# A change to a kernel

A Trainium2 kernel in raw Bass. Each change is traced through the code before it is run; then its result is given, and at the end why.

## The inputs

From the reference program:

~~~python
D_MODEL = 1024
BATCH = 1
SEQ = 512
DEPTH = 1
POOL_WINDOWS = (2, 4, 8, 16)
POOL_WIDTH = D_MODEL // 2
POOL_GROUP = POOL_WIDTH // len(POOL_WINDOWS)
HEAD_DIM = 64
N_HEADS = (D_MODEL // 2) // HEAD_DIM
N_KV_HEADS = 2
ATTN_WIDTH = N_HEADS * HEAD_DIM
KV_WIDTH = N_KV_HEADS * HEAD_DIM
WINDOW = 128
BLOCK = 128
ROPE_THETA = 500000.0
ROT_DIM = HEAD_DIM // 4
MIX_WIDTH = POOL_WIDTH + ATTN_WIDTH
IN_WIDTH = POOL_WIDTH + ATTN_WIDTH + 2 * KV_WIDTH
D_FF = 2816
EPS = 1e-6
NEG_INF = -1e30
NSA_HEADS = 8
NSA_KV_GROUPS = 2
NSA_GROUP = NSA_HEADS // NSA_KV_GROUPS
NSA_WIDTH = NSA_HEADS * HEAD_DIM
NSA_KV_WIDTH = NSA_KV_GROUPS * HEAD_DIM
CMP_BLOCK = 32
CMP_STRIDE = 16
CMP_SPAN = CMP_BLOCK // CMP_STRIDE
CMP_HIDDEN = 256
SLC_BLOCK = 64
SLC_RATIO = SLC_BLOCK // CMP_STRIDE
SLC_TOPK = 16
OVERLAP_W = (1, 2, 2, 2, 1)
WINDOW_2 = 512
WIN_QBLOCK = 128
REL_BUCKETS = 32
REL_MAX_DIST = 128
RWKV_HEADS = 8
RWKV_WIDTH = RWKV_HEADS * HEAD_DIM
LORA_W = 64
LORA_A = 64
def setup_inputs(seed=0):
    out = dict(first_inputs(seed))
    for name, value in second_inputs(seed + 1).items():
        if name != "x":
            out[name + "_2"] = value
    return out
def setup_inputs(seed=0):
    import zlib
    import numpy as np
    out = dict(_drawn_inputs(seed))
    spreads = {}
    factors = {'sinks': 6.346,
     'ffn2_post': 3.291,
     'q_norm_g_2': 8.0,
     'k_norm_g_2': 8.0,
     'cmp_pe_k_2': 8.0,
     'cmp_pe_v_2': 5.617,
     'rwkv_w2_2': 7.624,
     'rwkv_a0_2': 7.147,
     'rwkv_k_k_2': 24.587,
     'rwkv_k_a_2': 4.198,
     'rwkv_ln_g_2': 3.003,
     'rwkv_ln_b_2': 52.203,
     'conv_b_2': 8.0,
     'rel_bias_2': 7.447}
    for name, (base, spread) in spreads.items():
        noise = np.random.default_rng([zlib.crc32(name.encode()), seed]).standard_normal(out[name].shape)
        drawn = base * np.exp(spread * noise) if base else spread * noise
        out[name] = jnp.asarray(drawn.astype(out[name].dtype))
    for name, factor in factors.items():
        out[name] = (out[name] * factor).astype(out[name].dtype)
    return out
~~~

## The kernel

This version passes the check below. Parts that the changes do not touch are left out, as marked.

~~~python
import math
from contextlib import ExitStack
import concourse.bass as bass
from concourse import mybir
F32 = mybir.dt.float32
F32R = mybir.dt.float32r
I32 = mybir.dt.int32
ACT = mybir.ActivationFunctionType
ALU = mybir.AluOpType
AX_X = mybir.AxisListType.X
P = 128
S = 512
D = 1024
KD = D // P
NT = S // P
# ... lines 16 to 18 left out
NH = 8
HD = 64
C = 64
NCH = S // C
# ... lines 23 to 27 left out
RING = 4
# ... lines 29 to 33 left out
FIRST = {}
_n = 0
for _stage, _count in STREAM:
    FIRST[_stage] = _n
# ... lines 38 to 44 left out
COL = {}
# ... lines 46 to 54 left out
NUNIT = 2 * NT
NORMS = (("ffn1", KD), ("mix", KD), ("pool", 4), ("attn", 4), ("ffn2", KD), ("nsa", KD), ("conv", KD))
RSQRTS = (("ffn1_in", 1), ("ffn1_post", 1), ("mix_in", 1), ("pool_in", 1), ("attn_in", 1), ("wout_post", 1),
          ("ffn2_in", 1), ("ffn2_post", 1), ("nsa_in", 1), ("head", 7), ("kk", 4), ("gn", 4), ("conv_in", 1))
# ... lines 59 to 65 stand in the diff
    "pair_read": UPS + (("conv", KF),), "silu": UPS + (("conv", KF),), "a32": UPS + (("conv", 2 * KF),),
    "a_ready": UPS + (("conv", KF),), "sq": OUTS, "acc": OUTS, "y_read": OUTS, "scaled": OUTS,
    "acc_zero": tuple((tag, 1) for tag, _ in OUTS),
    "scores": (("swa", 2 * NUNIT), ("nsa", 10 * NUNIT)), "masked": (("swa", 4 * NUNIT), ("nsa", 10 * NUNIT)),
    "exp": (("swa", 4 * NUNIT), ("nsa", 12 * NUNIT)), "turned": (("swa", NUNIT), ("nsa", 0)),
    "out_read": (("swa", NUNIT), ("nsa", NUNIT)),
    "step": (("sinks", 1), ("angle", 10), ("sine", 1), ("rot", 12), ("win", 23), ("swa", 2 * NUNIT), ("cmp", 7),
             ("nsa_weight", 2 * NUNIT + 2), ("rw", 0)),
}
SHARED = {}
for _kind, _stages in FAMILIES.items():
    _n = 0
# ... lines 78 to 80 left out
def build(nc, x, positions, params, const, mix_const, w_pool, w_ffn1_gu, w_ffn1_down, w_in, w_out, w_ffn2_gu,
          w_ffn2_down, w_nsa, nsa_const, rel_bias, distance_code, cmp_pe, cmp_w1, cmp_w2,
          w_rwkv, rwkv_const, rwkv_w2a2, rwkv_g2, w_gates, w_merge, w_out_2, w_conv_up, w_conv_down, out):
    with ExitStack() as ctx:
        def sb(name, shape, dt=F32):
            return ctx.enter_context(nc.sbuf_tensor(name, shape, dt))
        sems = {}
        def sem(name):
            name = SHARED.get(name, (name, 0))[0]
            if name not in sems:
                sems[name] = ctx.enter_context(nc.semaphore(name))
            return sems[name]
        def nth(name, count):
            return sem(name), count + SHARED.get(name, (name, 0))[1]
        with ExitStack() as scope:
            xT = scope.enter_context(nc.sbuf_tensor("xT", [P, KD, S], F32))
# ... lines 97 to 105 left out
        ident, ones = cst[:, 0, :], cst[:, 1, :]
# ... lines 107 to 109 left out
        one = sb("one", [P, 1])
        sq = sb("sq", [P, 2, S])
        acc = sb("acc", [P, S])
        rstd = sb("rstd", [P, S])
        tmp = sb("tmp", [P, 2, S])
# ... lines 115 to 120 left out
        bank = [ctx.enter_context(nc.psum_tensor(f"bank{i}", [P, S], F32)) for i in range(8)]
        with ExitStack() as scope:
            h_hi = scope.enter_context(nc.sbuf_tensor("h_hi", [P, KD, S], F32R))
            h_lo = scope.enter_context(nc.sbuf_tensor("h_lo", [P, KD, S], F32R))
# ... lines 125 to 138 left out
        with ExitStack() as scope:
            x_tok = scope.enter_context(nc.sbuf_tensor("x_tok", [P, NT, D], F32))
        with ExitStack() as scope:
            def in_a(name, shape, dt=F32):
                return scope.enter_context(nc.sbuf_tensor(name, shape, dt))
            z = in_a("z", [P, 10, S])
            mixed = in_a("mixed", [P, KD, S])
            mcs = in_a("mcs", [P, 5 * P + 2 * P + 64])
            rot_of, dup_of = mcs[:, 0:P], [mcs[:, P * (1 + g):P * (2 + g)] for g in range(2)]
            dup_rot_of = [mcs[:, P * (3 + g):P * (4 + g)] for g in range(2)]
            band = mcs[:, 5 * P:7 * P]
            inv_count = mcs[:, 7 * P:7 * P + 64].rearrange("p (g t) -> p g t", g=4)
            wp = in_a("wp", [P, 4, P])
            pos = in_a("pos", [P, S], I32)
            ang = in_a("ang", [P, 3, S])
            cos_t, sin_t = in_a("cos_t", [P, S]), in_a("sin_t", [P, S])
            q_rot = in_a("q_rot", [P, 4, S])
            k_rot = in_a("k_rot", [P, 2, S])
# ... lines 157 to 163 stand in the diff
        with ExitStack() as scope:
            with ExitStack() as early:
                def in_e(name, shape, dt=F32):
                    return early.enter_context(nc.sbuf_tensor(name, shape, dt))
# ... lines 168 to 173 left out
            E = in_a("E", [P, 2, 8, S])
# ... lines 175 to 202 left out
        def param(name, k=0):
            return prm[:, COL[name] + k:COL[name] + k + 1]
        with ExitStack() as scope:
            pin = in_a("pin", [P, 14, S])
            yl = in_a("yl", [P, 4, S])
# ... lines 208 to 214 left out
        PREV, INV = SG, CUM
        gn_work = [sq[:, 0, :], sq[:, 1, :], tmp[:, 0, :], tmp[:, 1, :]]
# ... lines 217 to 227 stand in the diff
        bias_dram = nc.dram_tensor("bias_by_distance", (NH, 5 * P), F32)
        block = ctx.enter_context(nc.Block())
# ... lines 230 to 236 stand in the diff
                    sp.wait_ge(*nth("w_split", c - RING + 1))
                sp.dma_start(w_raw[:, s, 0:width], source).then_inc(sem(f"w_in{s}"), 16)
            def stream(c0, n, source, first=False):
                if first:
                    for u in range(RING):
# ... lines 242 to 259 left out
            sp.dma_start(mcs[:, :], mix_const).then_inc(sem("mix_const_in"), 16)
            sp.dma_start(pos[:, :], positions.partition_broadcast(P)).then_inc(sem("positions_in"), 16)
            sp.dma_start(wp[:, :, :], w_pool.rearrange("g c d -> c g d")).then_inc(sem("w_pool_in"), 16)
# ... lines 263 to 278 left out
            sp.dma_start(x_dram.ap(), xT[:, :, :].rearrange("p a b -> p (a b)")).then_inc(sem("x_out"), 16)
# ... lines 280 to 285 left out
            sp.wait_ge(*nth("oA_out", 16 * NT))
            for group in range(2):
                sp.wait_ge(*nth(f"fill_out{group}", 16 * sum(f // 4 % 2 == group for f in range(NFILL - LATE))))
            for i, (a, b) in enumerate(RW_GROUPS):
                c = RW_ORDER[a]
                to = pin[:, 12:14, :] if i == 0 else pin[:, c:12:4, :]
                sp.dma_start(to, fill_dram.ap()[:, a * S:b * S].rearrange("p (a b) -> p a b", b=S))\
                    .then_inc(sem(f"pin_in{i}"), 16)
            stream(FIRST["merge"], RING, whole(w_merge))
# ... lines 295 to 305 stand in the diff
            stream(FIRST["merge"] + RING, KD - RING, lambda c: whole(w_merge)(c + RING))
            stream(FIRST["w_out_2"], KD, whole(w_out_2))
            stream(FIRST["conv_up"], 2 * KF, whole(w_conv_up))
            stream_down(FIRST["conv_down"], w_conv_down)
            for n in range(NT):
# ... lines 311 to 313 left out
            sp.wait_ge(*nth("out_done", 16 * NT))
        @block.gpsimd
        def _(pool):
            def split(c, turn, s, width=CHUNK, first=False):
                pool.wait_ge(*nth(f"w_in{s}", (turn + 1) * 16))
                if not first:
                    pool.wait_ge(*nth("w_used", c - RING + 1))
                raw = w_raw[:, s, 0:width]
                nc.gpsimd.tensor_tensor(w_hi[:, s, 0:width], raw, one[:, 0:1].to_broadcast([P, width]), ALU.mult).then_inc(sem("w_rounded"), 1)
                pool.wait_ge(*nth("w_rounded", c + 1))
                nc.gpsimd.tensor_tensor(w_lo[:, s, 0:width], raw, w_hi[:, s, 0:width].bitcast(F32),
                                        ALU.subtract).then_inc(sem("w_split"), 1)
# ... lines 326 to 342 left out
            nc.gpsimd.memset(one[:, :], 1.0).then_inc(sem("one_set"), 1)
# ... lines 344 to 354 left out
            for m in range(4):
                for k in range(1, 6):
                    for half in range(2):
                        if k == 1:
                            pool.wait_ge(*nth("d_ready", 10 * m + half + 1))
                        else:
                            pool.wait_ge(*nth("level_x", 10 * m + 2 * (k - 2) + half + 1))
# ... lines 362 to 367 stand in the diff
            stream_down(FIRST["conv_down"])
        @block.tensor
        def _(pe):
            def chunk(c, s, k0, k1, rhs_hi, rhs_lo, dst, start, stop, each=None, w0=None):
                w0 = k0 if w0 is None else w0
                pe.wait_ge(*nth("w_split", c + 1))
                for k in range(k0, k1):
                    if each:
                        pe.wait_ge(*nth(each, k + 1))
                    hi = w_hi[:, s, (k - w0) * P:(k - w0 + 1) * P]
                    lo = w_lo[:, s, (k - w0) * P:(k - w0 + 1) * P]
                    nc.tensor.matmul(dst, hi, rhs_hi[:, k, :], start=start and k == k0, stop=False)
                    nc.tensor.matmul(dst, hi, rhs_lo[:, k, :], start=False, stop=False)
                    last = nc.tensor.matmul(dst, lo, rhs_hi[:, k, :], start=False, stop=stop and k == k1 - 1)
                return last
            def ffn_up(tag, c0):
                def body(i, first):
                    for u in range(2):
                        if not first:
                            pe.wait_ge(*nth(tag + "_pair_read", 2 * i + u - 1))
                        for v in range(2):
# ... lines 389 to 391 left out
                            last.then_inc(sem("w_used"), 1)
# ... lines 393 to 395 left out
            def ffn_down(tag, c0, read):
                pe.wait_ge(*nth(tag + "_a_ready", KF))
                def body(i, first):
                    for u in range(4):
                        if not first:
                            pe.wait_ge(*nth(read, 4 * i + u - 3))
                        for j, (a, b) in enumerate(DOWN_SPLIT):
                            v = 3 * u + j
                            last = chunk(12 * i + (c0 + v), (c0 + v) % RING, a, b, a_hi, a_lo, bank[4 + u][:, :],
                                         j == 0, j == 2)
# ... lines 406 to 415 stand in the diff
                    if wait is not None:
                        pe.wait_ge(*nth(read, wait))
                    chunk(c, (c0 + u) % RING, 0, KD, hi, lo, bank[4 + u % 4][:, :], True, True,
                          tag + "_h_ready" if first else None).then_inc(sem("w_used"), 1)
                for u in range(4):
                    tile(c0 + u, u, u == 0 and h_ready)
                with pe.Fori(1, n // 4) as i:
                    for u in range(4):
                        tile(i * 4 + (c0 + u), u, False, wait=i * 4 + (u - 3))
                for m in range(n - n % 4, n):
                    tile(c0 + m, m % 4, False, wait=m - 3)
# ... lines 427 to 439 left out
            def weigh_window(n, g, unit):
# ... lines 441 to 450 left out
                if unit:
                    pe.wait_ge(*nth("swa_out_read", unit))
                for h in range(4):
                    e, i = h % 2, h // 2
                    for b, j in enumerate(tiles):
                        last = nc.tensor.matmul(bank[6][64 * e:64 * e + 64, i * P:(i + 1) * P],
                                                v_tok[:, j, 64 * g:64 * g + 64], pT[:, b, h, :],
# ... lines 458 to 468 stand in the diff
            ffn_down("ffn1", FIRST["ffn1_down"], "ffn1_y_read")
# ... lines 470 to 500 stand in the diff
            attend_window(*units[0], 0)
# ... lines 502 to 513 stand in the diff
            ffn_up("ffn2", FIRST["ffn2_up"])
            ffn_down("ffn2", FIRST["ffn2_down"], "ffn2_y_read")
            pe.wait_ge(*nth("ffn2_acc", KD))
            nc.tensor.matmul(bank[0][:, :], ones, acc[:, :], start=True, stop=True).then_inc(sem("ffn2_post_sum"), 1)
            sum_squares("nsa", KD, "nsa_in_sq", "nsa_in_sq_used")
# ... lines 519 to 527 left out
            def fill(n=1):
                for f in range(filled[0], filled[0] + n):
# ... lines 530 to 533 left out
                    chunk(FIRST["rwkv"] + f, (FIRST["rwkv"] + f) % RING, 0, KD, h_hi, h_lo,
                          bank[fill_bank(f)][:, :], True, True).then_inc(sem("w_used"), 1)
# ... lines 536 to 713 left out
            for m in range(4):
# ... lines 715 to 776 left out
                for half in range(2):
# ... lines 778 to 781 left out
                    for u, (n, e) in enumerate(rounds[half]):
                        rows, at = slice(64 * e, 64 * e + 64), slice((u // 2) * P, (u // 2 + 1) * P)
# ... lines 784 to 792 left out
                        at = slice((u // 2) * HD, (u // 2 + 1) * HD)
# ... lines 794 to 806 left out
            for c in range(1, NCH):
# ... lines 808 to 810 left out
                at = slice(c * C, (c + 1) * C)
# ... lines 812 to 837 left out
            pe.wait_ge(*nth("gn_out", 4))
            pe.wait_ge(*nth("o_ready", KD))
            for m in range(KD):
# ... lines 841 to 844 left out
                chunk(c, c % RING, 4, 8, o_hi, o_lo, bank[b + 1][:, :], True, True, w0=0).then_inc(sem("w_used"), 1)
# ... lines 846 to 851 left out
            for n in range(NT):
                for h in range(2):
                    for k in range(4):
                        last = nc.tensor.transpose(bank[2 * n + h][:, k * P:(k + 1) * P],
                                                   xT[:, 4 * h + k, n * P:(n + 1) * P], ident)
# ... lines 857 to 876 stand in the diff
                        act.wait_ge(*nth("w_used", FIRST[tag + "_up"] + 4 * i + 2 * u + 1))
                        if not first:
                            act.wait_ge(*nth(tag + "_pair_read", 2 * i + u - 1))
                        nc.scalar.activation(tmp[:, u, :], bank[2 * u][:, :], ACT.Silu).then_inc(sem(tag + "_silu"), 1)
# ... lines 881 to 883 left out
            def copy_out(tag, c0, per, y):
                for m in range(KD):
                    act.wait_ge(*nth("w_used", c0 + per * (m + 1)))
                    if m >= 2:
                        act.wait_ge(*nth(tag + "_acc", m - 1))
                    nc.scalar.activation(sq[:, m % 2, :], bank[4 + m % 4][:, :], ACT.Square).then_inc(sem(tag + "_sq"), 1)
                    nc.scalar.activation(y[:, m, :], bank[4 + m % 4][:, :], ACT.Copy).then_inc(sem(tag + "_y_read"), 1)
# ... lines 891 to 894 left out
            inv_rms("ffn1_post", "ffn1_post_sum", 1)
            pre_norm("mix", "ffn1_x_ready")
            act.wait_ge(*nth("angle_step", 10))
# ... lines 898 to 908 stand in the diff
                width = (2 if n else 1) * P
                act.wait_ge(*nth("swa_masked", 4 * (unit + 1)))
                for h in range(4):
                    s = sc[:, unit % 2, h, 0:width]
                    nc.scalar.activation(s, s, ACT.Exp, bias=small[:, unit % 2, 0, h:h + 1], scale=-1.0,
# ... lines 914 to 917 left out
            def copies(n, g, unit):
                act.wait_ge(*nth("swa_turned", unit + 1))
                if unit:
                    act.wait_ge(*nth("swa_out", unit))
                for b in range(2 if n else 1):
                    last = nc.scalar.activation(pT[:, b, :, :].rearrange("p h t -> p (h t)"), bank[4 + b][:, :],
                                                ACT.Copy)
                last.then_inc(sem("swa_turned_read"), 1)
            def store_out(n, g, unit):
                act.wait_ge(*nth("swa_out", unit + 1))
                nc.scalar.activation(mixed[:, 4 + 2 * g:6 + 2 * g, n * P:(n + 1) * P],
                                     bank[6][:, 0:2 * P].rearrange("p (i t) -> p i t", i=2), ACT.Copy)\
# ... lines 930 to 941 stand in the diff
            pre_norm("ffn2", "wout_x_ready")
            ffn_up("ffn2")
            copy_out("ffn2", FIRST["ffn2_down"], 3, yT)
            inv_rms("ffn2_post", "ffn2_post_sum", 1)
            pre_norm("nsa", "ffn2_x_ready")
            for m in range(11):
                act.wait_ge(*nth("w_used", FIRST["nsa"] + m + 1))
                nc.scalar.activation(zn[:, m, :], bank[4 + m % 4][:, :], ACT.Copy).then_inc(sem("zn_read"), 1)
# ... lines 950 to 953 left out
            def fill_out(n=1):
                for f in range(filled[0], filled[0] + n):
                    act.wait_ge(*nth("w_used", FIRST["rwkv"] + f + 1))
# ... lines 957 to 967 left out
            def head_rms(i, width=S):
# ... lines 969 to 971 left out
                nc.scalar.activation(tmp[:, i % 2, 0:width], bank[i % 2][:, 0:width], ACT.Ln, bias=param("eps"),
                                     scale=1.0 / HD).then_inc(sem("head_ln"), 1)
# ... lines 974 to 1109 left out
            for m in range(4):
                act.wait_ge(*nth("gn_centred", m + 1))
                nc.scalar.activation(gn_work[m], yl[:, m, :], ACT.Square).then_inc(sem("gn_sq"), 1)
# ... lines 1113 to 1116 left out
            for m in range(4):
                act.wait_ge(*nth("gn_ln", m + 1))
                nc.scalar.activation(gn_work[m], gn_work[m], ACT.Exp, scale=-0.5).then_inc(sem("gn_rstd"), 1)
            pre_norm("conv", "conv_x_ready")
            with act.Fori(0, KF) as p:
                act.wait_ge(*nth("conv_pair_read", p + 1))
                nc.scalar.activation(sq[:, 0, :], tmp[:, 1, :], ACT.Silu).then_inc(sem("conv_silu"), 1)
        @block.vector
# ... lines 1125 to 1138 stand in the diff
                        p = 2 * i + u
                        dve.wait_ge(*nth(tag + "_silu", p + 1))
                        dve.wait_ge(*nth("w_used", FIRST[tag + "_up"] + 4 * i + 2 * u + 2))
                        hi, lo = (a[:, bass.ds(p, 1), :].rearrange("q a t -> q (a t)") for a in (a_hi, a_lo))
                        nc.vector.tensor_tensor(hi, tmp[:, u, :], bank[2 * u + 1][:, :], ALU.mult)\
# ... lines 1144 to 1173 left out
            sinks = prm[:, COL["sinks"]:COL["sinks"] + NH]
# ... lines 1175 to 1182 left out
            step = [0]
            def link(ins):
                step[0] += 1
                ins.then_inc(sem("angle_step"), 1)
                dve.wait_ge(*nth("angle_step", step[0]))
# ... lines 1188 to 1198 left out
            dve.wait_ge(*nth("sine", 2))
# ... lines 1200 to 1202 left out
            for i in range(6):
                dve.wait_ge(*nth("rot_done", i + 1))
                if i < 2:
                    b, r, to, factor = bank[2 * i][:, :], bank[2 * i + 1][:, :], k_rot[:, i, :], 1.0
                else:
                    b, to, factor = z[:, i, :], q_rot[:, i - 2, :], -0.125
                    r = bank[(i - 2) % 2 if i < 4 else i - 2][:, :]
                if i:
                    dve.wait_ge(*nth("rot_used", i))
                nc.vector.scalar_tensor_tensor(tmp[:, 0, :], b, factor, cos_t[:, :], ALU.mult, ALU.mult)\
                    .then_inc(sem("rot_step"), 1)
                nc.vector.scalar_tensor_tensor(tmp[:, 1, :], r, factor, sin_t[:, :], ALU.mult, ALU.mult)\
                    .then_inc(sem("rot_step"), 1)
                dve.wait_ge(*nth("rot_step", 2 * i + 2))
# ... lines 1217 to 1249 stand in the diff
            units = [(n, g) for n in range(NT) for g in range(2)]
            def mask(n, g, unit):
# ... lines 1252 to 1264 left out
                nc.vector.tensor_tensor(small[:, unit % 2, 2, :], small[:, unit % 2, 0, :], prm[:, c:c + 4],
                                        ALU.subtract).then_inc(sem("swa_sink_arg"), 1)
            def normalise(n, g, unit):
# ... lines 1268 to 1271 left out
                nc.vector.tensor_tensor(sm[:, 3, :], sm[:, 1, :], sm[:, 2, :], ALU.add).then_inc(sem("swa_step"), 1)
# ... lines 1273 to 1277 left out
                                            sm[:, 3, h:h + 1], None, ALU.mult).then_inc(sem("swa_probs"), 1)
            mask(*units[0], 0)
# ... lines 1280 to 1288 stand in the diff
            ffn_up("ffn2")
            sum_out("ffn2")
            post_norm("ffn2", "ffn2_post", 0.5, yT)
            pre_norm("nsa", "attn_norm", "nsa_h_ready")
# ... lines 1293 to 1312 left out
            for v in range(2):
                dve.wait_ge(*nth("nsa_read", 6))
                for half in range(2):
                    at = slice(8 * half, 8 * half + 8)
# ... lines 1317 to 1334 left out
            def link(ins):
                chain[0] += 1
                ins.then_inc(sem("cmp_step"), 1)
                dve.wait_ge(*nth("cmp_step", chain[0]))
# ... lines 1339 to 1382 left out
            def nsa_weights(n, g, unit):
                def link(ins):
                    wstep[0] += 1
                    ins.then_inc(sem("nsa_weight_step"), 1)
                    dve.wait_ge(*nth("nsa_weight_step", wstep[0]))
# ... lines 1388 to 1409 left out
            def link(ins):
                steps[0] += 1
                ins.then_inc(sem("rw_step"), 1)
                dve.wait_ge(*nth("rw_step", steps[0]))
# ... lines 1414 to 1468 left out
            for m in range(4):
# ... lines 1470 to 1503 left out
                for half in range(2):
                    dve.wait_ge(*nth("chunk_terms", 2 * m + half + 1))
                    at = slice(half * 2 * P, (half + 1) * 2 * P)
# ... lines 1507 to 1511 left out
                    for c in range(2):
                        mn = bank[c if half else 4 + c]
                        to = pin[:, 4 + m, at].rearrange("p (n c t) -> p c n t", n=2, c=2)[:, c, :, :]
                        nc.vector.tensor_tensor(to, pair_of(mn[:, 0:P]), eye2.unsqueeze(1).to_broadcast([P, 2, HD]),
                                                ALU.add)
                        to = pin[:, 8 + m, at].rearrange("p (n c t) -> p c n t", n=2, c=2)[:, c, :, :]
# ... lines 1518 to 1521 left out
            for c in range(NCH):
                at = slice(c * C, (c + 1) * C)
                if c < NCH - 1:
                    for e in range(2):
                        rows = slice(64 * e, 64 * e + 64)
                        to, n_ = state[rows, (c + 1) % 2, :, :], pin[rows, 8:12, at]
# ... lines 1528 to 1536 left out
                if c:
                    for e in range(2):
# ... lines 1539 to 1541 left out
                        nc.vector.tensor_tensor(y, y, bank[e][rows, 0:4 * HD].rearrange("p (m i) -> p m i", m=4),
                                                ALU.add).then_inc(sem("walk_read"), 1)
            dve.wait_ge(*nth("walk_read", 2 * (NCH - 1)))
# ... lines 1545 to 1549 left out
            for m in range(4):
                y = yl[:, m, :]
                dve.wait_ge(*nth("gn_rstd", m + 1))
                link(nc.vector.scalar_tensor_tensor(y, y, param("ln_g", m), gn_work[m], ALU.mult, ALU.mult))
                link(nc.vector.scalar_tensor_tensor(y, y, param("ln_b", m), bonus[:, m, :], ALU.add, ALU.add))
# ... lines 1555 to 1568 stand in the diff
                b = 2 * (m % 4)
                if m:
# ... lines 1571 to 1573 left out
                nc.vector.tensor_tensor(m_hi[:, m, :], sq[:, 0, :], sq[:, 1, :], ALU.add).then_inc(sem("gates_used"), 1)
# ... lines 1575 to 1579 left out
            for m in range(KD):
                dve.wait_ge(*nth("w_used", FIRST["w_out_2"] + m + 1))
# ... lines 1582 to 1584 left out
            def conv_pair(i, first):
                for u in range(2):
                    p = 2 * i + u
                    for v in range(2):
                        dve.wait_ge(*nth("w_used", FIRST["conv_up"] + 4 * i + 2 * u + v + 1))
# ... lines 1590 to 1621 left out
def _layouts(inputs):
# ... lines 1623 to 1632 left out
    one = {name: (a[0] if a.shape[0] == 1 and name not in ("x", "positions") else a) for name, a in inputs.items()}
# ... lines 1634 to 1665 left out
    inv_count = np.stack([1 / np.minimum(first, w) for w in (2, 4, 8, 16)]).astype(f32).reshape(1, 64).repeat(P, 0)
# ... lines 1667 to 1677 left out
    before, upto = (s // C == t // C) & (s < t), (s // C == t // C) & (s <= t)
# ... lines 1679 to 1690 left out
        w_in=blocks(one["w_in"])[[8, 9, 4, 5, 6, 7, 0, 1, 2, 3]], w_out=blocks(one["w_out"]),
# ... lines 1692 to 1717 left out
~~~

## The check

Each version is built for the chip and then run in the instruction-level simulator with its race detector on. The run must end, and the outputs must be finite and agree with the reference within bounds. A version can fail by a data race, a semaphore race, a deadlock, NaN or inf, wrong values, a read of memory that it has not written, or a refusal by the build. The simulator fills memory that was never written with NaN and refuses most reads of bytes that still belong to an earlier tile.

## Change 1, to the kernel above

~~~diff
--- before.py
+++ after.py
@@ -59,7 +59,7 @@
 UPS = (("ffn1", KF), ("ffn2", KF))
 OUTS = (("ffn1", KD), ("wout", KD), ("ffn2", KD))
 FAMILIES = {
-    "in_sq": NORMS, "in_sq_used": NORMS, "h32": tuple((tag, 2 * n) for tag, n in NORMS),
+    "in_sq": NORMS, "in_sq_used": NORMS, "h32": NORMS, "h_hi": NORMS,
     "h_ready": (("ffn1", KD), ("mix", KD), ("wout", KD), ("ffn2", KD), ("nsa", KD), ("conv", KD)),
     "x_ready": (("start", KD), ("ffn1", KD), ("wout", KD), ("ffn2", KD), ("conv", KD), ("end", KD)),
     "ln": RSQRTS, "rstd": RSQRTS, "post_sum": tuple((tag, 1) for tag, _ in OUTS),
@@ -157,7 +157,7 @@
             v_tok = in_a("v_tok", [P, NT, P])
             PAD = 16
             win = in_a("win", [P, 2, PAD + S])
-            dif = in_a("dif", [P, S])
+            dif_of = [in_a("dif", [P, S])[:, :], ang[:, 1, :]]
             sc = in_a("sc", [P, 2, 4, 2 * P])
             pT = in_a("pT", [P, 2, 4, P])
             small = in_a("small", [P, 2, 4, 4])
@@ -217,11 +217,10 @@
         mask4, reset = rstd, acc
         state = sq[:, :, 0:4 * HD].rearrange("p s (m i) -> p s m i", m=4)
         with ExitStack() as scope:
-            with ExitStack() as early:
-                oA2 = early.enter_context(nc.sbuf_tensor("oA2", [P, 4, S], F32))
             m_hi, m_lo = in_a("m_hi", [P, KD, S], F32R), in_a("m_lo", [P, KD, S], F32R)
             in_a("merge_pad", [P, 6 * S])
             o_hi, o_lo = in_a("o_hi", [P, KD, S], F32R), in_a("o_lo", [P, KD, S], F32R)
+            oA2 = in_a("oA2", [P, 4, S])
         oA_dram = nc.dram_tensor("nsa_out", (P, 4 * S), F32)
         fill_dram = nc.dram_tensor("rwkv_and_gates", (P, NFILL * S), F32)
         x_dram = nc.dram_tensor("x_between", (P, KD * S), F32)
@@ -230,7 +229,8 @@
         @block.sync
         def _(sp):
             sp.dma_start(cst[:, :, :], const.rearrange("p (a b) -> p a b", a=2)).then_inc(sem("const_in"), 16)
-            sp.dma_start(x_tok[:, :, :], x[0].rearrange("(n p) d -> p n d", p=P)).then_inc(sem("x_in"), 16)
+            for n in range(NT):
+                sp.dma_start(x_tok[:, n, :], x[0, n * P:(n + 1) * P, :]).then_inc(sem(f"x_in{n}"), 16)
             sp.dma_start(prm[:, :], params).then_inc(sem("params_in"), 16)
             def load(c, s, source, width=CHUNK, first=False):
                 if not first:
@@ -295,11 +295,10 @@
             sp.wait_ge(*nth("chunk_terms", 8))
             sp.dma_start(g2, rwkv_g2).then_inc(sem("g2_in"), 16)
             sp.wait_ge(*nth("chunk_terms_read", 8))
+            sp.dma_start(oA2[:, :, :].rearrange("p a b -> p (a b)"), oA_dram.ap()).then_inc(sem("oA_in"), 16)
             sp.wait_ge(*nth("fill_late", 16 * LATE))
             sp.dma_start(gates[:, :, :].rearrange("p a b -> p (a b)"), fill_dram.ap()[:, 14 * S:])\
                 .then_inc(sem("gates_in"), 16)
-            sp.wait_ge(*nth("walk_read", 2 * (NCH - 1)))
-            sp.dma_start(oA2[:, :, :].rearrange("p a b -> p (a b)"), oA_dram.ap()).then_inc(sem("oA_in"), 16)
             sp.wait_ge(*nth("x_out", 16))
             sp.wait_ge(*nth("gn_gate", 4))
             sp.dma_start(xT[:, :, :].rearrange("p a b -> p (a b)"), x_dram.ap()).then_inc(sem("x_back"), 16)
@@ -362,6 +361,17 @@
                         nc.gpsimd.tensor_tensor(OT[:, half, :, :], mats[:, half, :, 0:P],
                                                 level[k].unsqueeze(1).to_broadcast([P, 4, P]), ALU.mult)\
                             .then_inc(sem("level_mask"), 1)
+            pool.wait_ge(*nth("oA_in", 16))
+            for m in range(4):
+                nc.gpsimd.tensor_tensor(o_hi[:, m, :], oA2[:, m, :], one[:, 0:1].to_broadcast([P, S]), ALU.mult)\
+                    .then_inc(sem("oA_rounded"), 1)
+                pool.wait_ge(*nth("oA_rounded", m + 1))
+                nc.gpsimd.tensor_tensor(o_lo[:, m, :], oA2[:, m, :], o_hi[:, m, :].bitcast(F32), ALU.subtract)\
+                    .then_inc(sem("o_ready"), 1)
+            for m in range(4):
+                pool.wait_ge(*nth("gn_out", m + 1))
+                nc.gpsimd.tensor_tensor(o_lo[:, 4 + m, :], yl[:, m, :], o_hi[:, 4 + m, :].bitcast(F32), ALU.subtract)\
+                    .then_inc(sem("o_ready"), 1)
             stream(FIRST["merge"] + RING, KD - RING)
             stream(FIRST["w_out_2"], KD)
             stream(FIRST["conv_up"], 2 * KF)
@@ -406,10 +416,10 @@
                             last.then_inc(sem("w_used"), 1)
                 body(0, True)
                 body(1, False)
-            def sum_squares(tag, n, ready, used):
+            def sum_squares(tag, n, ready, used, b=0):
                 for k in range(n):
                     pe.wait_ge(*nth(ready, k + 1))
-                    nc.tensor.matmul(bank[0][:, :], ones, sq[:, k % 2, :], start=(k == 0),
+                    nc.tensor.matmul(bank[b][:, :], ones, sq[:, k % 2, :], start=(k == 0),
                                      stop=(k == n - 1)).then_inc(sem(used), 1)
             def project(tag, c0, n, read, h_ready=True, hi=h_hi, lo=h_lo):
                 def tile(c, u, first, wait=None):
@@ -458,11 +468,12 @@
                                                 start=(b == 0), stop=(b == len(tiles) - 1), skip_group_check=True)
                 last.then_inc(sem("swa_out"), 1)
             pe.wait_ge(*nth("const_in", 16))
-            pe.wait_ge(*nth("x_in", 16))
-            for k in range(KD):
-                for n in range(NT):
+            for n in range(NT):
+                pe.wait_ge(*nth(f"x_in{n}", 16))
+                for k in range(KD):
                     last = nc.tensor.transpose(bank[k][:, n * P:(n + 1) * P], x_tok[:, n, k * P:(k + 1) * P], ident)
-                last.then_inc(sem("x_turned"), 1)
+                    if n == NT - 1:
+                        last.then_inc(sem("x_turned"), 1)
             pe.wait_ge(*nth("start_x_ready", 1))
             sum_squares("ffn1", KD, "ffn1_in_sq", "ffn1_in_sq_used")
             ffn_up("ffn1", FIRST["ffn1_up"])
@@ -470,31 +481,37 @@
             pe.wait_ge(*nth("ffn1_acc", KD))
             nc.tensor.matmul(bank[0][:, :], ones, acc[:, :], start=True, stop=True).then_inc(sem("ffn1_post_sum"), 1)
             sum_squares("mix", KD, "mix_in_sq", "mix_in_sq_used")
-            project("mix", FIRST["w_in"], 10, "z_read")
-            pe.wait_ge(*nth("mix_const_in", 16))
-            for g in range(2):
-                pe.wait_ge(*nth("z_read", 1))
-                if g:
-                    pe.wait_ge(*nth("rot_used", 2 * g - 1))
-                nc.tensor.matmul(bank[2 * g][:, :], dup_of[g], z[:, 0, :], start=True, stop=True)
-                nc.tensor.matmul(bank[2 * g + 1][:, :], dup_rot_of[g], z[:, 0, :], start=True, stop=True)\
-                    .then_inc(sem("rot_done"), 1)
-            for i in range(4):
+            def mix_in(j):
+                if j >= 4:
+                    pe.wait_ge(*nth("z_read", j - 3 if j < 6 else j))
+                c = FIRST["w_in"] + j
+                chunk(c, c % RING, 0, KD, h_hi, h_lo, bank[4 + j % 4 if j < 6 else 7][:, :], True, True,
+                      "mix_h_ready" if j == 0 else None).then_inc(sem("w_used"), 1)
+            def rotate_q(i):
                 pe.wait_ge(*nth("z_read", 3 + i))
                 pe.wait_ge(*nth("rot_used", 1 + i // 2 if i < 2 else 1 + i))
                 nc.tensor.matmul(bank[i % 2 if i < 2 else i][:, :], rot_of, z[:, 2 + i, :], start=True, stop=True)\
                     .then_inc(sem("rot_done"), 1)
-            pe.wait_ge(*nth("z_read", 10))
+            mix_in(0)
+            mix_in(1)
+            pe.wait_ge(*nth("mix_const_in", 16))
+            pe.wait_ge(*nth("z_read", 1))
+            for g in range(2):
+                nc.tensor.matmul(bank[2 * g][:, :], dup_of[g], z[:, 0, :], start=True, stop=True)
+                nc.tensor.matmul(bank[2 * g + 1][:, :], dup_rot_of[g], z[:, 0, :], start=True, stop=True)\
+                    .then_inc(sem("rot_done"), 1)
+            mix_in(2)
+            mix_in(3)
+            rotate_q(0)
+            mix_in(4)
+            rotate_q(1)
+            mix_in(5)
+            rotate_q(2)
             for n in range(NT):
-                last = nc.tensor.transpose(bank[4][:, n * P:(n + 1) * P], z[:, 1, n * P:(n + 1) * P], ident)
+                last = nc.tensor.transpose(bank[6][:, n * P:(n + 1) * P], z[:, 1, n * P:(n + 1) * P], ident)
             last.then_inc(sem("v_turned"), 1)
-            for g in range(4):
-                pe.wait_ge(*nth("w_pool_in", 16))
-                pe.wait_ge(*nth("pool_diff", g + 1))
-                if g:
-                    pe.wait_ge(*nth("pooled", g))
-                nc.tensor.matmul(bank[7][:, :], wp[:, g, :], dif[:, :], start=True, stop=True)\
-                    .then_inc(sem("pool_product"), 1)
+            rotate_q(3)
+            pe.wait_ge(*nth("w_pool_in", 16))
             pe.wait_ge(*nth("rot_used", 6))
             pe.wait_ge(*nth("v_read", 1))
             units = [(n, g) for n in range(NT) for g in range(2)]
@@ -502,12 +519,34 @@
             for u, (n, g) in enumerate(units):
                 if u + 1 < len(units):
                     attend_window(*units[u + 1], u + 1)
+                if u < 4:
+                    mix_in(6 + u)
+                if u == len(units) - 1:
+                    pe.wait_ge(*nth("pooled", 4))
+                    sum_squares("pool", 4, "pool_in_sq", "pool_in_sq_used", 7)
                 weigh_window(n, g, u)
+                if 3 <= u < 7:
+                    pe.wait_ge(*nth("z_read", 10))
+                    pe.wait_ge(*nth("pool_diff", u - 2))
+                    if u > 3:
+                        pe.wait_ge(*nth("pooled", u - 3))
+                    nc.tensor.matmul(bank[7][:, :], wp[:, u - 3, :], dif_of[(u - 3) % 2], start=True, stop=True)\
+                        .then_inc(sem("pool_product"), 1)
             pe.wait_ge(*nth("swa_masked", 4 * len(units)))
-            sum_squares("pool", 4, "pool_in_sq", "pool_in_sq_used")
+            sum_squares("attn", 4, "attn_in_sq", "attn_in_sq_used")
+            pe.wait_ge(*nth("swa_out_read", len(units)))
             pe.wait_ge(*nth("pool_in_rstd", 1))
-            sum_squares("attn", 4, "attn_in_sq", "attn_in_sq_used")
-            project("wout", FIRST["w_out"], KD, "wout_y_read")
+            for k in (0, 4):
+                for u in range(4):
+                    c = FIRST["w_out"] + u
+                    last = chunk(c, c % RING, k, k + 4, h_hi, h_lo, bank[4 + u][:, :], k == 0, k == 4,
+                                 "wout_h_ready" if u == 0 else None, w0=0)
+                    if k:
+                        last.then_inc(sem("w_used"), 1)
+            for u in range(4, KD):
+                c = FIRST["w_out"] + u
+                pe.wait_ge(*nth("wout_y_read", u - 3))
+                chunk(c, c % RING, 0, KD, h_hi, h_lo, bank[u][:, :], True, True).then_inc(sem("w_used"), 1)
             pe.wait_ge(*nth("wout_acc", KD))
             nc.tensor.matmul(bank[0][:, :], ones, acc[:, :], start=True, stop=True).then_inc(sem("wout_post_sum"), 1)
             sum_squares("ffn2", KD, "ffn2_in_sq", "ffn2_in_sq_used")
@@ -857,20 +896,27 @@
                     last.then_inc(sem("out_turned"), 1)
         @block.scalar
         def _(act):
-            def inv_rms(tag, ready, count, n=D):
+            def round_h(tag, k0, n):
+                for k in range(n):
+                    act.wait_ge(*nth(tag + "_h32", k + 1))
+                    nc.scalar.activation(h_hi[:, k0 + k, :], tmp[:, k % 2, :], ACT.Copy).then_inc(sem(tag + "_h_hi"), 1)
+            def inv_rms(tag, ready, count, n=D, b=0):
                 act.wait_ge(*nth(ready, count))
-                nc.scalar.activation(rstd[:, :], bank[0][:, :], ACT.Ln, bias=param("eps"), scale=1.0 / n)\
+                nc.scalar.activation(rstd[:, :], bank[b][:, :], ACT.Ln, bias=param("eps"), scale=1.0 / n)\
                     .then_inc(sem(tag + "_ln"), 1)
                 act.wait_ge(*nth(tag + "_ln", 1))
                 nc.scalar.activation(rstd[:, :], rstd[:, :], ACT.Exp, scale=-0.5).then_inc(sem(tag + "_rstd"), 1)
-            def pre_norm(tag, x_ready, count=None, src=xT, k0=0, n=KD):
+            def pre_norm_sums(tag, x_ready, count, src, k0, n, b):
                 for k in range(n):
                     act.wait_ge(*nth(x_ready, k + 1 if count is None else count))
                     if k >= 2:
                         act.wait_ge(*nth(tag + "_in_sq_used", k - 1))
                     nc.scalar.activation(sq[:, k % 2, :], src[:, k0 + k, :], ACT.Square)\
                         .then_inc(sem(tag + "_in_sq"), 1)
-                inv_rms(tag + "_in", tag + "_in_sq_used", n, n * P)
+                inv_rms(tag + "_in", tag + "_in_sq_used", n, n * P, b)
+            def pre_norm(tag, x_ready, count=None, src=xT, k0=0, n=KD, b=0):
+                pre_norm_sums(tag, x_ready, count, src, k0, n, b)
+                round_h(tag, k0, n)
             def ffn_up(tag):
                 def body(i, first):
                     for u in range(2):
@@ -898,11 +944,14 @@
             nc.scalar.activation(sin_t[:, :], ang[:, 0, :], ACT.Sin).then_inc(sem("sine"), 1)
             nc.scalar.activation(cos_t[:, :], ang[:, 2, :], ACT.Sin, bias=param("half_pi"), scale=-1.0)\
                 .then_inc(sem("sine"), 1)
-            for m in range(10):
+            def copy_in(m):
                 act.wait_ge(*nth("w_used", FIRST["w_in"] + m + 1))
-                nc.scalar.activation(z[:, m, :], bank[4 + m % 4][:, :], ACT.Copy).then_inc(sem("z_read"), 1)
+                nc.scalar.activation(z[:, m, :], bank[4 + m % 4 if m < 6 else 7][:, :], ACT.Copy)\
+                    .then_inc(sem("z_read"), 1)
+            for m in range(6):
+                copy_in(m)
             act.wait_ge(*nth("v_turned", 1))
-            nc.scalar.activation(v_tok[:, :, :].rearrange("p n c -> p (n c)"), bank[4][:, :], ACT.Copy)\
+            nc.scalar.activation(v_tok[:, :, :].rearrange("p n c -> p (n c)"), bank[6][:, :], ACT.Copy)\
                 .then_inc(sem("v_read"), 1)
             units = [(n, g) for n in range(NT) for g in range(2)]
             def exps(n, g, unit):
@@ -930,12 +979,15 @@
                     .then_inc(sem("swa_out_read"), 1)
             exps(*units[0], 0)
             for u, (n, g) in enumerate(units):
-                copies(n, g, u)
                 if u + 1 < len(units):
                     exps(*units[u + 1], u + 1)
+                if u < 4:
+                    copy_in(6 + u)
+                if u == len(units) - 1:
+                    pre_norm_sums("pool", "pooled", 4, mixed, 0, 4, 7)
+                copies(n, g, u)
                 store_out(n, g, u)
-            pre_norm("pool", "pooled", 4, src=mixed, n=4)
-            act.wait_ge(*nth("pool_h32", 8))
+            round_h("pool", 0, 4)
             pre_norm("attn", "swa_out_read", len(units), src=mixed, k0=4, n=4)
             copy_out("wout", FIRST["w_out"], 1, mixed)
             inv_rms("wout_post", "wout_post_sum", 1)
@@ -1125,14 +1177,18 @@
         def _(dve):
             def pre_norm(tag, gain, ready, src=xT, k0=0, n=KD, done=0):
                 dve.wait_ge(*nth(tag + "_in_rstd", 1))
+                def rest(k):
+                    dve.wait_ge(*nth(tag + "_h_hi", k + 1))
+                    nc.vector.tensor_tensor(h_lo[:, k0 + k, :], tmp[:, k % 2, :], h_hi[:, k0 + k, :].bitcast(F32),
+                                            ALU.subtract).then_inc(sem(ready), 1)
                 for k in range(n):
-                    at = k0 + k
-                    for to, name in ((h_hi[:, at, :], "_h32"), (tmp[:, k % 2, :], "_h32")):
-                        nc.vector.scalar_tensor_tensor(to, src[:, at, :], param(gain, k), rstd[:, :], ALU.mult,
-                                                       ALU.mult).then_inc(sem(tag + name), 1)
-                    dve.wait_ge(*nth(tag + "_h32", 2 * k + 2))
-                    nc.vector.tensor_tensor(h_lo[:, at, :], tmp[:, k % 2, :], h_hi[:, at, :].bitcast(F32),
-                                            ALU.subtract).then_inc(sem(ready), 1)
+                    if k >= 2:
+                        dve.wait_ge(*nth(ready, done + k - 1))
+                    nc.vector.scalar_tensor_tensor(tmp[:, k % 2, :], src[:, k0 + k, :], param(gain, k), rstd[:, :],
+                                                   ALU.mult, ALU.mult).then_inc(sem(tag + "_h32"), 1)
+                    if k:
+                        rest(k - 1)
+                rest(n - 1)
             def ffn_up(tag):
                 def body(i, first):
                     for u in range(2):
@@ -1217,33 +1273,32 @@
                 nc.vector.tensor_tensor(to, tmp[:, 0, :], tmp[:, 1, :], ALU.add).then_inc(sem("rot_used"), 1)
             nc.vector.memset(win[:, :, 0:PAD], 0.0).then_inc(sem("win_step"), 1)
             dve.wait_ge(*nth("win_step", 1))
-            dve.wait_ge(*nth("z_read", 10))
             dve.wait_ge(*nth("mix_const_in", 16))
-            adds = 1
-            for g in range(4):
-                if g:
-                    dve.wait_ge(*nth("pool_product", g))
-                nc.vector.tensor_copy(win[:, 0, PAD:], z[:, 6 + g, :]).then_inc(sem("win_step"), 1)
-                adds += 1
-                dve.wait_ge(*nth("win_step", adds))
+            adds = [1]
+            def pool_link(ins):
+                adds[0] += 1
+                ins.then_inc(sem("win_step"), 1)
+                dve.wait_ge(*nth("win_step", adds[0]))
+            def pool_difference(g):
+                dve.wait_ge(*nth("z_read", 7 + g))
+                if g >= 2:
+                    dve.wait_ge(*nth("pool_product", g - 1))
+                dif, u = dif_of[g % 2], z[:, 6 + g, :]
+                pool_link(nc.vector.tensor_copy(win[:, 0, PAD:], u))
                 src = 0
                 for j in range(g + 1):
                     k = 1 << j
-                    nc.vector.tensor_tensor(win[:, 1 - src, PAD:], win[:, src, PAD:], win[:, src, PAD - k:PAD + S - k],
-                                            ALU.add).then_inc(sem("win_step"), 1)
+                    pool_link(nc.vector.tensor_tensor(win[:, 1 - src, PAD:], win[:, src, PAD:],
+                                                      win[:, src, PAD - k:PAD + S - k], ALU.add))
                     src = 1 - src
-                    adds += 1
-                    dve.wait_ge(*nth("win_step", adds))
-                u = z[:, 6 + g, :]
-                nc.vector.tensor_tensor(win[:, 1 - src, PAD:2 * PAD], win[:, src, PAD:2 * PAD], inv_count[:, g, :],
-                                        ALU.mult).then_inc(sem("win_step"), 1)
-                adds += 1
-                dve.wait_ge(*nth("win_step", adds))
-                nc.vector.tensor_tensor(dif[:, 0:PAD], win[:, 1 - src, PAD:2 * PAD], u[:, 0:PAD], ALU.subtract)\
-                    .then_inc(sem("win_step"), 1)
-                adds += 1
+                pool_link(nc.vector.tensor_tensor(win[:, 1 - src, PAD:2 * PAD], win[:, src, PAD:2 * PAD],
+                                                  inv_count[:, g, :], ALU.mult))
+                pool_link(nc.vector.tensor_tensor(dif[:, 0:PAD], win[:, 1 - src, PAD:2 * PAD], u[:, 0:PAD],
+                                                  ALU.subtract))
                 nc.vector.scalar_tensor_tensor(dif[:, PAD:], win[:, src, 2 * PAD:], 1.0 / (2 << g), u[:, PAD:],
                                                ALU.mult, ALU.subtract).then_inc(sem("pool_diff"), 1)
+                dve.wait_ge(*nth("pool_diff", g + 1))
+            def pooled(g):
                 dve.wait_ge(*nth("pool_product", g + 1))
                 nc.vector.tensor_scalar(mixed[:, g, :], bank[7][:, :], param("pool_scale", g), None, ALU.mult)\
                     .then_inc(sem("pooled"), 1)
@@ -1280,9 +1335,13 @@
             for u, (n, g) in enumerate(units):
                 if u + 1 < len(units):
                     mask(*units[u + 1], u + 1)
+                if u >= 4:
+                    pooled(u - 4)
                 normalise(n, g, u)
+                if u in (1, 2, 4, 5):
+                    pool_difference({1: 0, 2: 1, 4: 2, 5: 3}[u])
             pre_norm("pool", "g_pool", "wout_h_ready", src=mixed, n=4)
-            pre_norm("attn", "g_attn", "wout_h_ready", src=mixed, k0=4, n=4)
+            pre_norm("attn", "g_attn", "wout_h_ready", src=mixed, k0=4, n=4, done=4)
             sum_out("wout")
             post_norm("wout", "mix_post", 1.0, mixed)
             pre_norm("ffn2", "ffn2_pre", "ffn2_h_ready")
@@ -1555,14 +1614,6 @@
                 dve.wait_ge(*nth("gn_gate", m + 1))
                 nc.vector.tensor_tensor(o_hi[:, 4 + m, :], y, bank[4 + m][:, :], ALU.mult)
                 nc.vector.tensor_tensor(y, y, bank[4 + m][:, :], ALU.mult).then_inc(sem("gn_out"), 1)
-                dve.wait_ge(*nth("gn_out", m + 1))
-                nc.vector.tensor_tensor(o_lo[:, 4 + m, :], y, o_hi[:, 4 + m, :].bitcast(F32), ALU.subtract)\
-                    .then_inc(sem("o_ready"), 1)
-            dve.wait_ge(*nth("oA_in", 16))
-            for m in range(4):
-                link(nc.vector.tensor_copy(o_hi[:, m, :], oA2[:, m, :]))
-                nc.vector.tensor_tensor(o_lo[:, m, :], oA2[:, m, :], o_hi[:, m, :].bitcast(F32), ALU.subtract)\
-                    .then_inc(sem("o_ready"), 1)
             dve.wait_ge(*nth("merge_gate", 4))
             for m in range(KD):
                 dve.wait_ge(*nth("w_used", FIRST["merge"] + m + 1))
~~~

### Trace

1. Hunks in order.
 - FAMILIES: `h32` now n per tag; new family `h_hi`.
 - `dif` becomes `dif_of` = [dif, `ang[:, 1, :]`].
 - `oA2` moves from the `early` scope to after `o_lo`.
 - sync: x loads split into four, sems `x_in0..3`; the `oA_in` DMA moves before the `fill_late` wait, and the `walk_read` wait goes.
 - pool: `o_hi`/`o_lo` work moves here from vector.
 - tensor: `sum_squares` gets bank `b`; the transposes go n-outer; mix projection interleaved with rotation and attention; pool products and sums use bank 7; wout split by k halves.
 - scalar: `round_h`, `pre_norm_sums`, `copy_in`; copies reordered after exps.
 - vector: `pre_norm` pipelined; `pool_difference`/`pooled`; o work removed.

2. `h_hi` family. `nth(tag + "_h_hi", k+1)` gives names such as `ffn1_h_hi`; NORMS lists all seven tags, so each maps to a shared semaphore with a base. In `pre_norm`, k=0: scalar_tensor_tensor writes `tmp[:,0,:]`, `h32`=1. k=1: writes `tmp[:,1,:]`, then `rest(0)` waits `h_hi` 1 and writes `h_lo`, `ready`=done+1. k=2 waits `ready` done+1 before rewriting `tmp[:,0]`; ScalarE has read it, since `h_hi` 1 was waited. k=7 waits done+6, then `rest(6)`, `rest(7)`. ScalarE `round_h` waits `h32` k+1. For attn, done=4: k=2 waits 5, right. For pool done=0. For nsa and conv, `wout_h_ready` does not apply and done=0 fits KD counts. First two trips: who still reads `tmp`? Vector itself used it earlier; the rstd semaphore follows the sums.

3. Does every pre_norm on vector have a ScalarE partner? ScalarE calls: ffn1 (in the omitted region), mix, pool by `pre_norm_sums` plus `round_h`, attn, ffn2, nsa, conv. `round_h("attn", 4, 4)` uses `h_hi[:, 4+k]`, matching `k0`. Conv's `src` default is `xT`. Pairs match.

4. n-outer transposes. Loop n=0: eight transposes to banks 0..7, columns 0:128; n=3 increments `x_turned` eight times. PE completes matmuls in program order (the Trainium skill's TensorE page), so `x_turned` k+1 covers bank k's four columns. Vector reads bank k while PE writes bank k+1: different banks. Transposes carry the default start flags; each overwrites its own columns, and no accumulation is open. Holds.

5. mix_in banks: j=0..3 to banks 4..7; j=4 waits `z_read` 1 for bank 4; j=5 waits 2 for bank 5; j≥6 all bank 7, waiting `z_read` j: j=6 waits 6, covering j=3 on bank 7 (copied fourth); j=7 waits 7. Are banks 4..7 free of ffn1's y? `project` had the same first-four state: no read wait, with `mix_h_ready` behind the post norm. Rotation: k pair in banks 0..3 with `z_read` 1. Bank 0 held the mix sum, read by Ln before `mix_in_rstd`, before `mix_h_ready`. `rotate_q(0)` waits `z_read` 3, `rot_used` 1, bank 0; `rotate_q(1)` bank 1, `z_read` 4, `rot_used` 1, where vector i=0 read banks 0 and 1. `rotate_q(2)` bank 2, `rot_used` 3; `rotate_q(3)` bank 3, `rot_used` 4, and vector reads `bank[i-2]`. Of other engines' counts, vector's rotation loop waits only `rot_done`, in issue order 1..6; `z[:, 2+i]` is ready by the PE chain. `v` transposes write bank 6 after `rotate_q(2)`'s wait `z_read` 5, which covers j=2 (third copy). `z[:,1]` is read after `z_read` 5. Fine.

6. Weights: `w_used` for chunks j=6..9 rises inside the units loop; `split` needs `w_used` c-3, and the stream is in the same order. ScalarE's `copy_in(6+u)` waits `w_used`; wout chunks come later in order. In the split wout, four chunks w_out 0..3 occupy all four ring slots; `w_split` for c=3 needs `w_used` up to c-4, all earlier. Then u in range(4,8) waits `w_split` c, which needs `w_used` of c-4, already given. `rhs_hi[:, k]` with `w0=0` picks weight columns k*P. `last` gains `w_used` in u order. Only u==0 waits `wout_h_ready` k+1 for 0..3, then 4..7; later u follow in PE order.

7. wout accumulation groups: banks 4..7, start at k==0, stop at second half; four groups in four different banks, so `first_mm` touches only its own. Before the first, `swa_out_read` 8 covers bank 6; banks 4, 5 (`turned`) were read by `copies` before `store_out` on ScalarE; bank 7 by `pool_in_rstd`, after the Ln. Rounds u=4..7 wait `wout_y_read` u-3 and use `bank[u]`; ScalarE reads bank 4+m%4. Square precedes Copy in ScalarE's queue. Good.

8. Deadlock hunt in the units loop. PE u=0: attend 1, mix_in(6), weigh 0. ScalarE u=0: exps 1, copy_in 6, copies 0, store 0. Vector u=0: mask 1, normalise 0. PE u=1: attend 2, mix_in(7) waits `z_read` 7, weigh 1. Vector u=1: mask 2, normalise 1, `pool_difference(0)` waits `z_read` 7. u=2: difference(1), `z_read` 8. u=3: PE mix_in(9) waits `z_read` 9, weigh 3, then waits `z_read` 10: ScalarE `copy_in(9)` at u=3, before copies 3. `pool_diff` 1, product 0 in bank 7. u=4: PE weigh 4 first, needing vector `normalise(4)`; vector u=4 does mask 5, `pooled(0)`, which waits `pool_product` 1, given at PE u=3, then normalise 4, difference(2) waiting `pool_product` 1. PE u=4 end: `pool_diff` 2, given at vector u=2, and `pooled` 1. u=5: vector `pooled(1)` needs product 2 from PE u=4; difference(3) waits product 2. PE u=5 end: `pool_diff` 3. u=6: `pooled(2)` needs product 3; PE end product 4 with `pool_diff` 4. u=7: vector `pooled(3)` needs product 4; PE waits `pooled` 4, then sums; ScalarE u=7 does Squares, waits `in_sq_used`, Ln, Exp, then copies 7. No cycle among printed waits.

9. ScalarE's pool sums at u=7 write `sq` and `rstd`. Does the window work use those or `tmp`? The window work uses `sc`, `small`, `pT`; `sm` lines are partly left out. Vector's later pre_norm waits rstd. The attn sums write `sq` again: `sq[:,0]` rewritten after `round_h("pool")`, whose `pool_in_rstd` followed all `in_sq_used`. The attn Ln writes `rstd` while vector's pool norm reads it: ScalarE passed `pool_h32` 4 in `round_h`, so all four reads are complete. Attn `sum_squares` on bank 0 follows the `swa_masked` wait. Good.

10. Semaphore order across shared families: `win_step` total. g uses 1 copy + (g+1) adds + 2, that is 4,5,6,7 = 22, plus memset 1 = 23; the table's ("win", 23). Previously also 23. The last `dif[:, 0:PAD]` link is now waited. But `step` is one family with sinks, angle and `swa` between: base of `swa` = 1+10+1+12+23 = 47, in program order win then swa. Now `swa_step` increments from `normalise(0)` come before `win_step` reaches 23. `FAMILIES["step"]` lists `("win", 23), ("swa", 2 * NUNIT)`, so `win_step` and `swa_step` share one semaphore with static offsets.

11. Test that with numbers. After memset the count is 24+1 = 25 (24 before: 1+10+1+12). `normalise(0)` increments `swa_step`, lifting the semaphore to 26, and its wait for `swa_step` 1 is `nth` = 47+1 = 48 (the waits on `swa_step` lie in the left-out lines 1268 to 1277). NUNIT = 8, and 2*NUNIT = 16 means two increments a unit. The wait would need 48 while the semaphore holds 26 or 27; the remaining win increments come from vector itself, in `pool_difference` after `normalise(1)`. The printed `ins` order on vector puts them behind. Is the semaphore truly shared? `sem` maps `SHARED.get(name)`; SHARED is filled from FAMILIES with `_kind`; the lines 78-80 are left out, but `nth` adds the base and `param` use agrees.

12. Does `normalise` wait on `swa_step`? It computes `sm[:,3] = sm[:,1] + sm[:,2]` with `swa_step` +1 and then uses `sm[:, 3, h:h+1]` as a scalar of the multiply. The Trainium skill's VectorE page says such a read on the same engine is stale without a semaphore, so a wait on `swa_step` stands in the left-out 1273-1277. It would be for at least 47+1 and would meet only 26 or so: vector stops, PE's `weigh_window(0)` stops for `swa_probs`, everything follows.

13. The remaining places: `oA2` now lies after `o_lo`; the dropped `walk_read` wait depends on what that address overlaps, and the scopes are left out. GpSimd operands are all SBUF; `o_hi` 4..7 comes from vector, in order before `gn_out`. `ang[:,1]` is past its use after the sines. No printed line refutes these.

14. Weighing: the shared `step` count is met on every schedule in the first unit, well before `oA2`. The forecast is that vector waits for a `step` value which only its own later `pool_difference` calls could supply, so the run hangs.

Verdict before the run: it deadlocks (chance of passing: 7 in 100).

### Result

The version deadlocked.

~~~text
DeadlockException: Deadlock detected!
simulate(): machine quiescent with 58 timeline(s) still parked — deadlock:
  core 0 I-10455: parked on SemWait { wait: SyncWait { sync_type: semaphore, id: 221, ant_name: Some("step"), wait_mode: sem_ge_imm, wait_value: Some(48), wait_reg: None }, receive_overhead_ns: 7 }
  core 0 I-1177: parked on SemWait { wait: SyncWait { sync_type: semaphore, id: 111, ant_name: Some("w_used"), wait_mode: sem_ge_reg, wait_value: None, wait_reg: Some("Pool_tmp_1174") }, receive_overhead_ns: 35 }
  core 0 I-12485: parked on SemWait { wait: SyncWait { sync_type: semaphore, id: 110, ant_name: Some("w_split"), wait_mode: sem_ge_reg, wait_value: None, wait_reg: Some("SP_tmp_290") }, receive_overhead_ns: 0 }
  core 0 I-3024: parked on SemWait { wait: SyncWait { sync_type: semaphore, id: 161, ant_name: Some("swa_probs"), wait_mode: sem_ge_imm, wait_value: Some(4), wait_reg: None }, receive_overhead_ns: 29 }
[cut]
~~~

## Trying a fix

Steps 10 to 12 found it: I-10455 is parked on `step` for 48, which is the `swa` base 47 plus 1, while vector's remaining `win` increments stand behind it. The interleaved `win` counts need another semaphore; sharing one with `oA_rounded` adds none to the total.

~~~diff
--- before.py
+++ after.py
@@ -70,5 +70,6 @@
     "exp": (("swa", 4 * NUNIT), ("nsa", 12 * NUNIT)), "turned": (("swa", NUNIT), ("nsa", 0)),
     "out_read": (("swa", NUNIT), ("nsa", NUNIT)),
-    "step": (("sinks", 1), ("angle", 10), ("sine", 1), ("rot", 12), ("win", 23), ("swa", 2 * NUNIT), ("cmp", 7),
+    "rounded": (("win", 23), ("oA", 4)),
+    "step": (("sinks", 1), ("angle", 10), ("sine", 1), ("rot", 12), ("swa", 2 * NUNIT), ("cmp", 7),
              ("nsa_weight", 2 * NUNIT + 2), ("rw", 0)),
 }
@@ -1272,12 +1273,12 @@
                 dve.wait_ge(*nth("rot_step", 2 * i + 2))
                 nc.vector.tensor_tensor(to, tmp[:, 0, :], tmp[:, 1, :], ALU.add).then_inc(sem("rot_used"), 1)
-            nc.vector.memset(win[:, :, 0:PAD], 0.0).then_inc(sem("win_step"), 1)
-            dve.wait_ge(*nth("win_step", 1))
+            nc.vector.memset(win[:, :, 0:PAD], 0.0).then_inc(sem("win_rounded"), 1)
+            dve.wait_ge(*nth("win_rounded", 1))
             dve.wait_ge(*nth("mix_const_in", 16))
             adds = [1]
             def pool_link(ins):
                 adds[0] += 1
-                ins.then_inc(sem("win_step"), 1)
-                dve.wait_ge(*nth("win_step", adds[0]))
+                ins.then_inc(sem("win_rounded"), 1)
+                dve.wait_ge(*nth("win_rounded", adds[0]))
             def pool_difference(g):
                 dve.wait_ge(*nth("z_read", 7 + g))
~~~

The `swa` base falls to 24, which is all that vector has counted before the units, and the `win` waits count only `win` increments. The 23 are complete before GpSimd adds its four for `oA`, far behind in the program. Remaining risks are the left-out lines 78 to 80, assumed to build names as tag and kind, and a second fault hidden behind the hang, above all the new place of `oA2` without the `walk_read` wait. Chance of passing: 72 in 100.

The patched version failed with a data race.

~~~text
RaceCondition: Single-core race (core 0)
WRITE(tmp) without proper synchronization with prior op READ(tmp) which is DVE instruction #319, but this WRITE is only synchronized with DVE instructions through #318.
Prior Instruction I-10657 : DVE TensorTensor wait:S[h_hi]>=19 out=[dt.float32r@h_lo_set+1024:[[4096, 128], [1, 512]]] in=[dt.float32@tmp_set:[[1024, 128], [1, 512]], dt.float32@h_hi_set+1024:[[4096, 128], [1, 512]]] op=AluOpType.subtract  update:S[h_ready]++1
[cut]
~~~

### A second try, on top of the first

The deadlock is gone, and a race that it hid now shows. The prior operation waits for `h_hi` at least 19: `ffn1` and `mix` take 16, so it is `rest(2)` of pool, which reads `tmp[:, 0, :]`. The racing write to `tmp` is then the first one of attn, k=0. Its wait for `attn_in_rstd` carries ScalarE's knowledge of `pool_h32` 4, the multiply issued just before `rest(2)`; this matches #318 against #319. `if k >= 2` gives the first two writes no wait for vector's own reads. At k=1 `tmp[:, 1, :]` has the same slip against `rest(3)`. With done=4, attn needs `wout_h_ready` 3 at k=0 and 4 at k=1, exactly `done + k - 1`. The other calls have done=0, and their rstd wait follows the earlier vector work through `x_ready` or `pooled`.

~~~diff
--- before.py
+++ after.py
@@ -1184,5 +1184,5 @@
                                             ALU.subtract).then_inc(sem(ready), 1)
                 for k in range(n):
-                    if k >= 2:
+                    if k >= 2 or done:
                         dve.wait_ge(*nth(ready, done + k - 1))
                     nc.vector.scalar_tensor_tensor(tmp[:, k % 2, :], src[:, k0 + k, :], param(gain, k), rstd[:, :],
~~~

Vector already issued `rest(2)` and `rest(3)` of pool before attn starts, so counts 3 and 4 arrive without help from another engine and no deadlock can follow. The calls with done=0 keep their code. No count changes. The open risk lies further on: the early `oA_in` DMA and GpSimd's writes of `o_hi` and `o_lo` during the walk rest on addresses in left-out lines, and the run has not reached them. Chance of passing: 73 in 100.

The patched version passed the check.

The passing run confirms both repairs together in the simulator; the patched version was not run on a chip. The patch cures both faults and gives up no part of the change: the added waits order only reads that really precede the rewrites. The kind naming assumed for the left-out lines 78 to 80 held. No run tested the move of `oA2` alone. That the other calls are all ordered rests partly on left-out lines.

## Why change 1 failed

The rule comes from the code: `nth` adds a fixed base to every wait on a shared semaphore, so a wait on a later member passes only if the shared count can reach that base plus its own count by increments that do not themselves depend on the wait. Here the missing `win` increments stood behind it in vector's own queue. In the other direction, an increment of a later member that comes too soon can let a wait on an earlier member pass early. In the kernel before the change all four pool differences preceded the units. A chip would hang too (not run): the Trainium skill's PSUM page calls VectorE's queue strict FIFO.

The second rule: before VectorE rewrites a slot such as `tmp[:, 0, :]` with new data, it needs a wait, or for its own reads an explicit drain, that covers the slot's last reader. A wait on the increment of another engine's compute instruction covers that engine's own compute up to the increment and what it had itself waited for, but not a read by the writer that it had not waited for. The old `pre_norm` waited for `_h32` at `2 * k + 2` after both multiplies of each k, and those waits also covered the subtractions before them. Change 1 took that wait away.

The trace in hindsight. The forecast was right. Steps 10 and 11 decided it. The message settles the doubt over left-out lines in steps 11 and 12, since it shows `step` awaited at 48.

Step 2 is false where it closes `tmp` reuse with "the rstd semaphore follows the sums". `attn_in_rstd` follows `round_h("pool")`, which waits for `pool_h32` and not for `wout_h_ready`. The deadlock hid this fault, and the first try's run showed it as a data race.

Step 11's "`param` use agrees" is false: `param` indexes `COL` columns.

Step 13's view of `oA2` rested on left-out lines. The patched version passed with `oA2` in its new place.

To carry over. When a change moves increments past another member of a shared semaphore whose waits carry a fixed base, add up the count that can be reached at each wait of the later member, with what other engines can still add without it, and compare it with the base plus the count waited for. Check too that no wait of the earlier member can pass on increments of the later one. When it thins the waits of a slot's reuse, look for the last reader across calls as well as within one.
